# A change to a kernel

A Trainium2 kernel in Tile. Each change is traced through the code before it is run; then its result is given, and at the end why.

## The inputs

From the reference program:

~~~python
D_MODEL = 1024
BATCH = 1
SEQ = 512
DEPTH = 1
CHUNK = 64
D_MIX = D_MODEL
D_MLSTM = D_MIX // 2
N_MLSTM_HEADS = 4
DH_MLSTM = D_MLSTM // N_MLSTM_HEADS
CONV_W = 4
D_GMLP = D_MIX - D_MLSTM
N_GMLP_GROUPS = 8
DG_GMLP = D_GMLP // N_GMLP_GROUPS
GMLP_BLOCK = 128
D_IN = 4 * D_MLSTM + 2 * N_MLSTM_HEADS + 2 * D_GMLP
N_EXPERT_GROUPS = 4
EXPERTS_PER_GROUP = 8
N_EXPERTS = N_EXPERT_GROUPS * EXPERTS_PER_GROUP
TOP_K = 2
D_FF_EXPERT = 512
MOE_BLOCK = 128
EPS = 1e-6
DEPTH_2 = 2
N_MIXERS = 2
N_HGRN_LAYERS = (DEPTH_2 + 1) // 2
N_ATTN_LAYERS = DEPTH_2 // 2
HGRN_EXPAND = 128
HGRN_HEADS = D_MODEL // HGRN_EXPAND
HGRN_KEY_DIM = HGRN_EXPAND
HGRN_VAL_DIM = D_MODEL // HGRN_HEADS
HGRN_QK_WIDTH = HGRN_HEADS * HGRN_KEY_DIM
HGRN_V_WIDTH = HGRN_HEADS * HGRN_VAL_DIM
HGRN_IN_WIDTH = 2 * HGRN_QK_WIDTH + 2 * HGRN_V_WIDTH
HGRN_CHUNK = 64
ATTN_HEAD_DIM = 128
DILATED_GROUPS = ((128, 1), (512, 4), (2048, 16))
HEADS_PER_GROUP = 4
N_GROUPS = len(DILATED_GROUPS)
def setup_inputs(seed=0):
    out = dict(first_inputs(seed))
    for name, value in second_inputs(seed + 1).items():
        if name != "x":
            out[name + "_2"] = value
    return out
def setup_inputs(seed=0):
    import zlib
    import numpy as np
    out = dict(_drawn_inputs(seed))
    spreads = {}
    factors = {'b_igate': 64.0,
     'g_gmlp_v': 128.384,
     'b_spatial': 200.0,
     'b_router_group': 3.001,
     'b_router_expert': 3.042,
     'norm_mix_2': 3.174,
     'norm_ffn_2': 3.084,
     'hgrn_lb_logits_2': 2.816,
     'hgrn_out_norm_2': 4.092,
     'final_norm_2': 7.119}
    for name, (base, spread) in spreads.items():
        noise = np.random.default_rng([zlib.crc32(name.encode()), seed]).standard_normal(out[name].shape)
        drawn = base * np.exp(spread * noise) if base else spread * noise
        out[name] = __import__('jax').numpy.asarray(drawn.astype(out[name].dtype))
    for name, factor in factors.items():
        out[name] = (out[name] * factor).astype(out[name].dtype)
    return out
~~~

## The kernel

This version passes the check below. Parts that the changes do not touch are left out, as marked.

~~~python
from contextlib import ExitStack
import math
import numpy as np
import concourse.bass as bass
import concourse.tile as tile
from concourse import mybir
import concourse._compat as _compat
def _warn_once_fixed(msg, *args, **kwargs):
    pass
_compat.warn_once_per_call_stack = _warn_once_fixed
_compat.log.warn_once_per_call_stack = _warn_once_fixed
FT = mybir.dt.float32
# ... lines 13 to 24 left out
class Kern:
    def __init__(s, tc, a):
        s.tc, s.nc, s.a = tc, tc.nc, a
        s.slot = 0
# ... lines 29 to 51 left out
    def evac_split(s, H, L, src, g=None, eng=None, then=None):
        eng = eng or s.nc.vector
        if g is None:
            return s.nc.scalar.copy(H, src), eng.tensor_sub(L, src, H.bitcast(FT))
# ... lines 56 to 64 left out
    def wload(s, src, parts=None, w=None):
# ... lines 66 to 70 left out
        if tag is None:
            w = []
            for i, nm in enumerate(("wH", "wL")):
                t = s.whl.tile([128, 1024], FR, name=nm)
                t = t.bitcast(FT)
                w.append(t)
# ... lines 77 to 81 left out
        if parts is not None:
            for i in range(2):
                parts[i].append((to[i], src[:, i * 1024:(i + 1) * 1024]))
# ... lines 85 to 114 left out
    def transpose_rows(s, h, i, x, halves=(0, 4)):
        nc = s.nc
        for k in halves:
            ps = s.ps.tile([128, 4, 128], FT, name="aux")
            for kk in range(4):
                nc.tensor.transpose(ps[:, kk, :], h[:, i, (k + kk) * 128:(k + kk + 1) * 128], s.ident)
# ... lines 121 to 165 left out
    def spread(s, rc, pool, then=None):
        ps = s.ps.tile([128, 4, 128], FT, name="aux")
        for i in range(4):
            t = s.nc.tensor.transpose(ps[:, i], rc[:, i:i + 1].to_broadcast([128, 128]), s.ident)
# ... lines 170 to 172 left out
        s.nc.scalar.copy(rb, ps.rearrange("p a b -> p (a b)"))
# ... lines 174 to 187 left out
    def dense(s, units, act, token_major, ks=None, blocks=False, g=None, order=None, pre=None):
        nc = s.nc
        out = []
        for _ in range(4):
            o = s.pm.tile([128, 512], FT, name="mm")
            out.append(o)
# ... lines 194 to 203 left out
        for k, j in order or [(k, j) for k in range(n) for j in range(4)]:
# ... lines 205 to 215 left out
            for p, (l, r) in enumerate(ops):
                s.mms.append(nc.tensor.matmul(out[j], l, r, start=(seen[j] == 0 and p == 0),
# ... lines 218 to 227 left out
    def out_rows(s, h, w, act, k0=0, rc=None):
# ... lines 229 to 231 left out
        for i in range(4):
            js = slice(i * 128, (i + 1) * 128)
            for n in range(2):
                o = s.pm.tile([128, 512], FT, name="mm")
# ... lines 236 to 241 left out
    def out_tiles(s, h, ws, act, rc=None):
        W = [[s.wsplit(w, u) for u in range(2)] for w in ws]
        aH, aL = act
        for i in range(4):
            js = slice(i * 128, (i + 1) * 128)
            for n in range(2):
                o = s.pm.tile([128, 512], FT, name="mm")
# ... lines 249 to 265 left out
def mixer(s, h, later):
# ... lines 267 to 271 left out
    for i in range(4):
        nc.sync.dma_start(h[:, i], a["x"][i * 128:(i + 1) * 128])
        if i in (0, 3):
            Wv.append(s.wload(a["w_in"][len(Wv)]))
# ... lines 276 to 324 left out
    gp = s.pm.tile([128, 512], FT, name="mm")
# ... lines 326 to 350 left out
    for J in range(4):
# ... lines 352 to 360 left out
        nc.tensor.transpose(pc[:, J, :], cb, s.ident[0:4, 0:4])
        nc.tensor.transpose(pc[:, 4 + J, :], M[:, 128 * J:128 * J + 128], s.ident[0:4, 0:4])
        rowA.append(rs)
# ... lines 364 to 368 left out
    for hd in range(4):
        PT = []
        for J in range(4):
# ... lines 372 to 380 left out
            pt = s.wk.tile([128, n], FT, name=f"pt{J}")
            v.scalar_tensor_tensor(pt, S[:, :n], 128.0 ** -0.5, E[:, :n], op0=OP.mult, op1=OP.mult)
            PT.append(pt)
# ... lines 384 to 394 left out
    for i in range(4):
        nc.scalar.activation(vg[:, i], o[i], AF.Gelu_apprx_tanh, scale=rc[:, i:i + 1])
        sq = s.wk.tile([128, 512], FT, name="t2")
        nc.scalar.activation(sq, vg[:, i], AF.Square, accum_out=vss[:, i:i + 1])
    vr = s.rsqrt(vss, 1.0 / 512, 4)
    for i in range(4):
        v.scalar_tensor_tensor(vg[:, i], vg[:, i], vr[:, i:i + 1], gv, op0=OP.mult, op1=OP.mult)
    u = cst.tile([128, 4, 512], FT, name="u")
    o = s.dense(unit_list([s.wload(a["w_in"][10 + i]) for i in range(2)]), x, True, g=g1)
    for i in range(4):
        nc.scalar.activation(u[:, i], o[i], AF.Gelu_apprx_tanh, scale=rc[:, i:i + 1])
    aq = cst.tile([128, 4, 4], FT, name="aq")
    v.tensor_scalar(aq, nq, -1.0, None, op0=OP.mult)
    v.tensor_tensor(aq, aq, nq, op=OP.max)
    v.tensor_tensor(aq, aq, eM, op=OP.max)
    v.reciprocal(aq, aq)
    zss = cst.tile([128, 4, 4], FT, name="zss")
    zz = so
    for i in range(4):
        sq = s.wk.tile([128, 512], FT, name="t2")
        nc.scalar.activation(sq, zz[:, i], AF.Square)
        v.tensor_reduce(zss[:, i], sq.rearrange("p (g c) -> p g c", g=4), axis=AX.X, op=OP.add)
    v.tensor_mul(zss, zss, aq)
    v.tensor_mul(zss, zss, aq)
    zr = s.rsqrt(zss.rearrange("p a b -> p (a b)"), 1.0 / 128, 16)
    v.tensor_mul(zr, zr, aq.rearrange("p a b -> p (a b)"))
    for i in range(4):
        v.tensor_mul(z[:, i], z[:, i], zr[:, 4 * i:4 * i + 4, None].to_broadcast([128, 4, 128]))
    for g in range(8):
        gs = slice(g * 64, (g + 1) * 64)
        mx = s.ps.tile([128, 4, 64], FT, name="aux")
        nc.tensor.matmul(mx, wsp[:, g], vg[:, :, gs], start=True, stop=True)
        v.scalar_tensor_tensor(u[:, :, gs], mx, bs[:, g:g + 1], u[:, :, gs], op0=OP.add, op1=OP.mult)
    gss = cst.tile([128, 4, 8], FT, name="gss")
    for i in range(4):
        sq = s.wk.tile([128, 512], FT, name="t2")
        nc.scalar.activation(sq, u[:, i], AF.Square)
        v.tensor_reduce(gss[:, i], sq.rearrange("p (g c) -> p g c", g=8), axis=AX.X, op=OP.add)
    gr = s.rsqrt(gss.rearrange("p a b -> p (a b)"), 1.0 / 64, 32)
    for i in range(4):
        v.tensor_mul(u[:, i].rearrange("p (g c) -> p g c", g=8), u[:, i].rearrange("p (g c) -> p g c", g=8),
                     gr[:, 8 * i:8 * i + 8, None].to_broadcast([128, 8, 64]))
    def y_T(src, k0):
        for e in range(4):
            ps = s.ps.tile([128, 512], FT, name="aux")
            for i in range(4):
                nc.tensor.transpose(ps[:, i * 128:(i + 1) * 128], src[:, i, e * 128:(e + 1) * 128], s.ident)
            s.evac_split(yT[0][:, k0 + e], yT[1][:, k0 + e], ps, gy[:, k0 + e:k0 + e + 1])
    def out_part(k0):
        for n in range(2):
            s.out_half(h, n, s.wload(a["w_out"][(k0 // 4) * 2 + n]), yT, [k0, k0 + 1, k0 + 2, k0 + 3], tiles=(k0 == 4 and n == 1))
    yT = s.split_x()
    y_T(zz, 0)
    out_part(0)
    y_T(u, 4)
    out_part(4)
def pack_mixer(I):
    c = np.ascontiguousarray
    w = I["w_in"][0]
    def half(cols):
        return c(w[:, cols].reshape(2, 4, 128, 512).transpose(0, 2, 1, 3).reshape(2, 128, 2048))
    order = [slice(1024, 1536), slice(0, 512), slice(512, 1024), slice(1536, 2048), slice(2568, 3080), slice(2056, 2568)]
    d = {}
    d["w_in"] = np.concatenate([half(o) for o in order])
    wif = np.zeros((128, 8, 128), np.float32)
    wif[:, :, 0:4] = w[:, 2048:2052].reshape(8, 128, 4).transpose(1, 0, 2)
    wif[:, :, 32:36] = w[:, 2052:2056].reshape(8, 128, 4).transpose(1, 0, 2)
    d["w_if"] = wif
    d["b_if"] = c(np.stack([I["b_igate"][0], I["b_fgate"][0]], 1))
    d["conv"] = c(I["conv_qk"][0].reshape(4, 8, 128).transpose(2, 1, 0))
    d["g_y"] = c(np.concatenate([I["g_mlstm_out"][0], I["g_gmlp_out"][0]]).reshape(8, 128).T)
    d["g_gmlp_v"] = I["g_gmlp_v"][0]
    d["norm1_g"] = c(I["norm1_g"][0].reshape(8, 128).T)
    d["b_sp"] = c(I["b_spatial"][0].T)
    d["w_sp"] = c(I["w_spatial"][0].transpose(2, 0, 1))
    wo = I["w_out"][0].reshape(2, 4, 128, 2, 512).transpose(0, 3, 2, 1, 4)
    d["w_out"] = c(wo.reshape(4, 128, 2048))
    e = np.zeros((36, 4, 128), np.float32)
    for i in range(4):
        e[i, i] = e[32 + i, i] = 1
# ... lines 475 to 481 stand in the diff
    wr = rt.tile([128, 8, 36], FT, name="wr")
    nc.scalar.dma_start(wr, a["w_rt"])
    brt = rt.tile([128, 36], FT, name="brt")
    nc.scalar.dma_start(brt, bass.AP(tensor=a["b_rt"].tensor, offset=a["b_rt"].offset, ap=[[0, 128], [1, 36]]))
    tab = rt.tile([128, 3, 128], FT, name="tab")
    nc.scalar.dma_start(tab, a["moe_tab"])
    io = rt.tile([128, 512], FT, name="io")
    nc.scalar.dma_start(io, a["iota512"])
    order = rt.tile([128, 2, 128], BF, name="order")
    starts = rt.tile([128, 32], BF, name="starts")
    nc.gpsimd.memset(order[:, 1], 1.0)
    nc.gpsimd.tensor_copy(order[:, 0], tab[:, 2])
    nc.gpsimd.tensor_scalar(starts, tab[:, 0, 0:32], 1.0 / 128, None, op0=OP.mult)
    for k in range(8):
        v.tensor_scalar(wr[:, k], wr[:, k], g2[:, k:k + 1], None, op0=OP.mult)
    nc.gpsimd.memset(s.sd, 0.0)
    nc.gpsimd.tensor_copy(s.sd[:, :, 1], tab[:, 1, 0:4])
    nc.gpsimd.tensor_scalar(s.sd[:, :, 5], tab[:, 1, 0:4], -1024.0, None, op0=OP.add)
    return g2, wr, brt, tab, io, order, starts
def moe(s, h, tables, early):
    nc, a, tc = s.nc, s.a, s.tc
    v = nc.vector
    mo, wk, late, sd = s.mo, s.wk, s.late, s.sd
    g2, wr, brt, tab, io, order, starts = tables
    row = tab[:, 0]
    eid, movable, twice = row[:, 32:64], tab[:, 1, 32:64], tab[:, 1, 64:96]
    strict, ones = order[:, 0], order[:, 1]
    def T(name, *shape, p=128, dt=FT):
        t = mo.tile([p, *shape], dt, name=name)
        return t
    def features(other):
        return (late if other else s.rt).tile([128, 8, 128], FT, name="xg", bufs=1)
    first = [s.pm.tile([128, 4, 128], FT, name="gu", bufs=2) for _ in range(2)]
    rc = s.small.tile([128, 4], FT, name="rc", bufs=2)
    def columns(i):
        xt = features(i == 3)
        if i == 3:
            s.row_scales(h, rc, i)
        pt = []
        for k in (0, 4):
            ps = s.ps.tile([128, 4, 128], FT, name="aux")
            for kk in range(4):
                pt.append(nc.tensor.transpose(ps[:, kk, :], h[:, i, (k + kk) * 128:(k + kk + 1) * 128], s.ident))
            if k and i == 3:
                v.tensor_copy(xt[:, 4:8], ps)
            else:
                nc.scalar.copy(xt[:, k:k + 4], ps)
# ... lines 529 to 535 stand in the diff
    def in_order(*groups):
        for g, n in zip(groups, groups[1:]):
            for m in n:
                s.after(m, g[-1])
    lg, pen, l1 = T("lg", 4, 36), T("pen", 4, 4), T("l1", 4, 32)
    A = T("A", 4, 32, dt=BF)
    E = T("E", 2, 4, 32)
    gm, m1, m2, sm = T("gm", 4), T("m1", 4), T("m2", 4), T("sm", 3, 4)
    gl = lg[:, :, 0:4]
    def choose(i, pl):
        c = slice(i, i + 1)
        def maximum(x, powers, m, e, f):
            v.tensor_reduce(m[:, c], x, axis=AX.X, op=OP.max)
            v.scalar_tensor_tensor(e, x, m[:, c], powers, op0=OP.is_equal, op1=OP.mult, accum_out=sm[:, f, c])
        def first(out, e, f, op):
            v.tensor_scalar(out, e, 2.0, sm[:, f, c], op0=OP.mult, op1=op)
        l, p = l1[:, i], pen[:, i]
        v.scalar_tensor_tensor(lg[:, i], pl, rc[:, c], brt, op0=OP.mult, op1=OP.add)
        maximum(gl[:, i], row[:, 96:100], gm, p, 0)
        first(p, p, 0, OP.is_le)
        v.scalar_tensor_tensor(l.rearrange("p (g e) -> p g e", g=4), p[:, :, None].to_broadcast([128, 4, 8]), -1e30,
                               lg[:, i, 4:36].rearrange("p (g e) -> p g e", g=4), op0=OP.mult, op1=OP.add)
        for r, m in enumerate((m1, m2)):
            e = E[:, r, i]
            maximum(l, row[:, 64:96], m, e, 1 + r)
            first(e, e, 1 + r, OP.is_gt)
            if r == 0:
                v.scalar_tensor_tensor(l, e, -2e30, l, op0=OP.mult, op1=OP.add)
        return v.tensor_add(A[:, i], E[:, 0, i], E[:, 1, i])
    eg, pg, d, q = T("eg", 4, 4), T("pg", 4), T("d", 4), T("q", 4)
    def weigh(then, ranked):
        s.after(v.tensor_tensor(eg, gl, gm[:, :, None].to_broadcast([128, 4, 4]), op=OP.subtract), then)
        s.after(nc.scalar.activation(eg, eg, AF.Exp), ranked)
        s.after(v.tensor_sub(d, m2, m1), then)
        s.after(nc.scalar.activation(d, d, AF.Exp), ranked)
        s.after(nc.scalar.copy(sd[:, :, 0], rc), ranked)
        def rest(then):
            first = wk.tile([128, 4, 32], FT, name="first", tag="pq", bufs=1)
            v.tensor_tensor(first, E[:, 0], eid[:, None, :].to_broadcast([128, 4, 32]), op=OP.mult)
            v.tensor_reduce(sd[:, :, 2], first, axis=AX.X, op=OP.add)
            s.after(v.tensor_reduce(pg, eg, axis=AX.X, op=OP.add), then)
            v.scalar_tensor_tensor(q, d, 1.0, pg, op0=OP.add, op1=OP.mult)
            v.reciprocal(q, q)
            v.tensor_mul(sd[:, :, 4], q, d)
            v.tensor_sub(sd[:, :, 3], q, sd[:, :, 4])
        return rest
    rank = T("rank", 5, 32)
    slot, sq = T("slot", 2, 4), T("sq", 5, 2, 4)
    xs = [T(f"xs{i}", 1024) for i in range(2)]
    for x in xs:
        nc.gpsimd.memset(x, 0.0)
    def onehots():
        return wk.tile([128, 4, 128], FT, name="oh", bufs=2)
    oh = onehots()
    def place(i):
        p = s.pm.tile([128, 2, 32], FT, name="dn", bufs=4)
        for j in range(i + 1):
            t = nc.tensor.matmul(p[:, 0], strict if j == i else ones, A[:, j], start=(j == 0), stop=(j == i))
            s.after(t, s.turned)
        if i == 3:
            for j in range(4):
                nc.tensor.matmul(p[:, 1], ones, A[:, j], start=(j == 0), stop=(j == 3))
        c = nc.scalar.copy(rank[:, i], p[:, 0])
        if i == 3:
            c = nc.scalar.copy(rank[:, 4], p[:, 1])
        for e in range(2):
            r = v.scalar_tensor_tensor(oh[:, i, 64 * e:64 * e + 64], io[:, 0:64], rank[:, i, e:e + 1],
                                       A[:, i, e:e + 1].to_broadcast([128, 64]), op0=OP.is_equal, op1=OP.mult)
        return r, c
    def side_of(oh, then=None):
        ps = s.pm.tile([128, 16], FT, name="dn", bufs=4)
        for i in range(4):
            s.turned = nc.tensor.matmul(ps, oh[:, i], sd[:, i], start=(i == 0), stop=(i == 3))
            if then:
                s.after(s.turned, then)
        k = wk.tile([128, 16], FT, name="kept", bufs=3)
        nc.scalar.copy(k, ps)
        return k
    def at_slots(sl, cols, n):
        oh = onehots()
        for i in range(4):
            for j in range(0, 128, n):
                o = oh[:, i, j:j + n]
                v.tensor_scalar(o, cols, sl[:, 0, i:i + 1], None, op0=OP.is_equal)
                v.scalar_tensor_tensor(o, cols, sl[:, 1, i:i + 1], o, op0=OP.is_equal, op1=OP.add)
        return oh
    def in_pair(p):
        return at_slots(sq[:, p // 4], io[:, 128 * (p % 4):128 * (p % 4) + 128], 128)
    def prepare(p, oh, then):
        side = side_of(oh, then)
        at = wk.tile([128, 1], I32, name="at", bufs=2)
        v.tensor_scalar(at, side[:, 5:6], 1024.0, None, op0=OP.add)
        nc.gpsimd.indirect_dma_start(xs[p % 2], None, s.rows, bass.IndirectOffsetOnAxis(ap=at, axis=0),
                                     bounds_check=511, oob_is_err=False)
        return side
    def pick(i):
        for k in range(8):
            t = nc.tensor.matmul(first[k // 4][:, k % 4], h[:, i, k * 128:(k + 1) * 128], oh[:, i],
                                 start=(i == 0 and k % 4 == 0), stop=(i == 3), skip_group_check=True)
            s.after(t, s.turned)
        s.turned = t
    out = s.mms
    pls, pt, mm = [], [], []
    for i in range(4):
        nc.gpsimd.dma_start(s.rows[i * 128:(i + 1) * 128], h[:, i])
        xt, t = columns(i)
        pt.append(t)
# ... lines 643 to 656 stand in the diff
        key, e0, hit, fl = T("key", 32), T("e0", 1), T("hit", 32), T("fl", 1)
        r = v.scalar_tensor_tensor(key, cn, float(CAP), eid, op0=OP.is_gt, op1=OP.mult)
        s.after(r, last)
        v.tensor_reduce(e0, key, axis=AX.X, op=OP.max)
        v.scalar_tensor_tensor(hit, eid, e0, movable, op0=OP.is_equal, op1=OP.mult, accum_out=fl)
        mv, by = T("mv", 32), T("by", 1)
        v.tensor_scalar(by, e0, -1.0, float(TWICE), op0=OP.mult, op1=OP.add)
        v.scalar_tensor_tensor(mv, twice, fl, hit, op0=OP.mult, op1=OP.subtract)
        v.tensor_scalar(mv, mv, by, -1.0, op0=OP.mult, op1=OP.mult)
        v.tensor_add(mv, eid, mv)
        nb, oe, ob = T("nb", 32), T("oe", 32), T("ob", 32)
        past = wk.tile([128, 32, 512 // CAP - 1], FT, name="past", tag="pq", bufs=1)
        v.tensor_tensor(past, cn[:, :, None].to_broadcast([128, 32, 512 // CAP - 1]),
                        row[:, None, 1:512 // CAP].to_broadcast([128, 32, 512 // CAP - 1]), op=OP.is_gt)
        v.tensor_reduce(nb, past, axis=AX.X, op=OP.add)
        v.tensor_sub(nb, nb, hit)
        v.tensor_tensor_scan(oe, io[:, 1:2].to_broadcast([128, 32]), nb, 0.0, op0=OP.mult, op1=OP.add)
        v.tensor_sub(ob, oe, nb)
        c = T("c", 4, 32)
        g, d1, d2, base = (c[:, k] for k in range(4))
        v.tensor_scalar(d1, ob, float(CAP), -float(NB * CAP), op0=OP.mult, op1=OP.add)
        v.tensor_mul(g, d1, hit)
        v.scalar_tensor_tensor(d2, hit, -float(CAP), g, op0=OP.mult, op1=OP.add)
        v.tensor_sub(d1, d1, g)
        v.tensor_scalar(base, mv, float(CAP), None, op0=OP.mult)
        v.scalar_tensor_tensor(d1, d1, float((NE + NB - 1) * CAP), base, op0=OP.add, op1=OP.subtract)
        x, t1, t2 = rank[:, 0:4], l1, T("t2", 4, 32)
        def wide(y):
            return y[:, None].to_broadcast([128, 4, 32])
        v.scalar_tensor_tensor(t1, x, float(CAP), wide(d1), op0=OP.is_ge, op1=OP.mult)
        v.scalar_tensor_tensor(t2, x, float(2 * CAP), wide(d2), op0=OP.is_ge, op1=OP.mult)
        v.tensor_add(t1, t1, t2)
        v.tensor_add(t1, t1, x)
        v.tensor_add(t1, t1, wide(base))
        q = wk.tile([128, 2, 4, 32], FT, name="pq", tag="pq", bufs=1)
        v.tensor_mul(q, E, t1[:, None].to_broadcast([128, 2, 4, 32]))
        f = wk.tile([128, 2, 4], FT, name="pf", bufs=1)
        v.tensor_reduce(f, q, axis=AX.X, op=OP.add)
        last = v.tensor_tensor(sq, f[:, None].to_broadcast([128, 5, 2, 4]),
                               tab[:, 1, 100:105, None, None].to_broadcast([128, 5, 2, 4]), op=OP.subtract)
        s.after(v.tensor_scalar(slot, f, -float(NE * CAP), None, op0=OP.add), last)
        ei = T("ei", NB + 1 + NE, p=1, dt=I32)
        r = v.tensor_copy(ei[:, NB + 1:], mv[0:1])
        s.after(r, last)
        s.after(v.tensor_copy(ei[:, NB:NB + 1], oe[0:1, 31:32]), last)
        ef = T("ef", NB)
        pairs = T("pairs", 16)
        m2_ = mv.rearrange("p (g b) -> p g b", b=2)
        s.after(v.tensor_copy(pairs[0:64], m2_[0:64, :, 0]), last)
        s.after(v.tensor_copy(pairs[64:128], m2_[64:128, :, 1]), last)
        def blocks(then):
            b1 = late.tile([128, NB, 32], FT, name="b1", tag="ot", bufs=2)
            b2 = late.tile([128, NB, 32], FT, name="b2", tag="ot", bufs=2)
            bb = row[:, 100:100 + NB, None].to_broadcast([128, NB, 32])
            s.after(v.tensor_tensor(b1, ob[:, None, :].to_broadcast([128, NB, 32]), bb, op=OP.is_le), then)
            s.after(v.tensor_tensor(b2, oe[:, None, :].to_broadcast([128, NB, 32]), bb, op=OP.is_gt), then)
            v.tensor_mul(b1, b1, b2)
            v.tensor_tensor(b1, b1, eid[:, None, :].to_broadcast([128, NB, 32]), op=OP.mult)
            v.tensor_reduce(ef, b1, axis=AX.X, op=OP.add)
            v.tensor_copy(ei[:, 0:NB], ef[0:1])
        return ei, ef, mv, pairs, blocks, last
    def aside(side, m, e):
        ax = wk.tile([128, 3], FT, name="ax", bufs=3)
        v.tensor_copy(ax[:m, 0:2], side[:m, 0:2])
        v.scalar_tensor_tensor(ax[:m, 2:3], side[:m, 2:3], e, side[:m, 3:4], op0=OP.is_equal, op1=OP.mult)
        v.tensor_add(ax[:m, 2:3], ax[:m, 2:3], side[:m, 4:5])
        return ax
    def gains(xg, k, ps, m):
        return v.tensor_tensor(xg[:, k:k + 4, :m], ps[:, :, :m], g2[:, k:k + 4, None].to_broadcast([128, 4, m]), op=OP.mult)
    def turn(x, side, e, odd, between):
        xg = features(odd)
        for k in (0, 4):
            ps = s.ps.tile([128, 4, 128], FT, name="aux")
            then = s.turned
            for kk in range(4):
                s.turned = nc.tensor.transpose(ps[:, kk], x[:, (k + kk) * 128:(k + kk + 1) * 128], s.ident)
                s.after(s.turned, then)
            for kk in range(4):
                nc.scalar.activation(xg[:, k + kk], ps[:, kk], AF.Copy, scale=g2[:, k + kk:k + kk + 1])
            if not k:
                r = between()
        return xg, aside(side, 128, e), r
    def prepare_over(oh, then=None):
        side = side_of(oh, then)
        at = wk.tile([128, 1], I32, name="at", bufs=2)
        v.scalar_tensor_tensor(at, side[:, 5:6], 2.0, tab[:, 1, 110:111], op0=OP.mult, op1=OP.add)
        x = wk.tile([128, 512], FT, name="xo", tag="pq", bufs=1)
# ... lines 744 to 749 left out
    def turn_over(x, side, e):
# ... lines 751 to 753 left out
        for k in range(4):
            s.turned = nc.tensor.transpose(ps[:, k], x[:, k * 128:(k + 1) * 128], s.ident)
# ... lines 756 to 759 left out
    def hidden(pg_, pu, ax, m, between=None):
# ... lines 761 to 764 left out
        pt = s.ps.tile([128, 4, 128], FT, name="aux")
        for f in range(4):
            s.turned = nc.tensor.transpose(pt[:, f, :m], sg[:m, f * 128:(f + 1) * 128], s.ident[:m, :m])
# ... lines 768 to 770 left out
        nc.scalar.copy(hT[:, :, :m], pt[:, :, :m])
# ... lines 772 to 779 left out
    def scatter(n, y, ot, m, then=None, add_then=None):
        for i in range(4):
            pc = s.pm.tile([128, 512], FT, name="dn", bufs=4)
# ... lines 783 to 797 left out
    def gate_up():
        return [s.pm.tile([128, 512], FT, name="gu", bufs=2) for _ in range(2)]
    def mlp(cur, W, extra, then, midway):
# ... lines 801 to 819 left out
        for n in range(2):
            pd = s.pm.tile([128, 512], FT, name="dn", bufs=4)
# ... lines 822 to 827 left out
            y.append(weighted(pd, ax, 128))
# ... lines 829 to 837 left out
    def fold_pair(inner):
        if inner:
            return [late.tile([64, 512], FT, name="fold", tag="ot", bufs=2) for _ in range(2)]
        return [s.junk.tile([64, 512], FT, name="fold", tag="junk"), wk.tile([64, 512], FT, name="fold", tag="pq", bufs=1)]
    def fold(ps, t):
        nc.scalar.copy(t, ps[64:128])
        v.tensor_add(t, ps[0:64], t)
        return t
    def half_sums(xg, part, w, t):
        ps = s.pm.tile([128, 512], FT, name="dn", bufs=4)
        for k in range(4):
            for b in range(2):
                m = nc.tensor.matmul(ps[64 * b:64 * b + 64], xg[:, k + 4 * b, :CAP], part(w, b, k),
                                     start=(k == 0), stop=(k == 3))
        return fold(ps, t), m
    def rest(gu, ax, part, inner=False):
        hT, ot = hidden(*gu, ax, CAP, flush)
        room = fold_pair(inner)
        for n in range(2):
            pd = s.pm.tile([128, 512], FT, name="dn", bufs=4)
            for f in range(2):
                for b in range(2):
                    nc.tensor.matmul(pd[64 * b:64 * b + 64], hT[:, f + 2 * b, :CAP], part(2, n, f + 2 * b),
                                     start=(f == 0), stop=(f == 1))
            scatter(n, weighted(fold(pd, room[n]), ax, CAP), ot, CAP)
    def loads(E2):
        W = [([None] * 2, [None] * 2, [None] * 2) for _ in range(2)]
        def load(w, hf, b, e):
            src = a[("w_gate", "w_up", "w_down")[w]][bass.ds(e, 1), hf].rearrange("a p n -> p (a n)")
            W[b][w][hf] = s.wload(src)
        return W, [lambda w=w, hf=hf, b=b, e=e: load(w, hf, b, e)
                   for w in range(3) for hf in range(2) for b, e in enumerate(E2)]
    def overflow_block(it):
        hot = wk.tile([128, NB], FT, name="hot", bufs=1)
        eb = wk.tile([128, 1], FT, name="eb", bufs=1)
        v.scalar_tensor_tensor(hot, row[:, 100:100 + NB], count, ef, op0=OP.is_equal, op1=OP.mult, accum_out=eb)
        v.tensor_scalar(count, count, 1.0, None, op0=OP.add)
        now = wk.tile([128, 2, 4], FT, name="now", bufs=1)
        v.tensor_copy(now, slot)
        v.tensor_scalar(slot, slot, -float(CAP), None, op0=OP.add)
        e = nc.values_load(ei[0:1, bass.ds(it, 1)], engines=(ET.SP,), min_val=0, max_val=NE - 1,
                           skip_runtime_bounds_check_because=why)
        xo, ao = turn_over(*prepare_over(over_slots(now)), eb[0:CAP])
        pieces = []
        def part(w, hf, k):
            t = late.tile([128, 512], FR, name="piece", tag=("yH", "yL")[len(pieces) % 2], bufs=2)
            t = t.bitcast(FT)
            pieces.append(t)
            src = a[("w_gate", "w_up", "w_down")[w]][bass.ds(e, 1), hf].rearrange("a p n -> p (a n)")
            nc.sync.dma_start(t, src[:, k * 512:(k + 1) * 512])
            return t
        room = fold_pair(True)
        rest([half_sums(xo, part, w, room[w])[0] for w in range(2)], ao, part, True)
    def expert(j):
        return nc.values_load(ei[0:1, j:j + 1], engines=(ET.SP,), min_val=0, max_val=NE - 1,
                              skip_runtime_bounds_check_because=why)
    why = "sums of one-hots over the experts"
    ahead = len(s.slots) - 12
    W, ls = loads((0, 1))
    for l in ls:
        l()
    W1, ls = loads((2, 3))
    for l in ls[:ahead]:
        l()
    xg = features(False)
    with tc.high_priority(offset=400):
        for k, ps in enumerate(first):
            gains(xg, 4 * k, ps, 128)
    ei, ef, places, pairs, blocks, last = slots(placed)
    weigh_rest(last)
    count = T("count", 1)
    v.memset(count, 0.0)
    cur = [xg, None]
    oh, oh0 = in_pair(1), oh
    side = None
    extra = nx = xo = s.done = None
    for p in range(16):
        if p == 15:
            s.slots, s.slot = s.slots[:-len(s.own)], s.slot % len(s.slots)
        E2 = nx
        if p < 15:
            nx = [expert(NB + 3 + 2 * p + b) for b in range(2)] if p else (2, 3)
        if p == 1:
            W = W1
            for l in ls[ahead:]:
                l()
        elif p:
# ... lines 925 to 931 stand in the diff
                overflow_block(it)
        over = 2 * p + 2 == TWICE
        if over:
            oh = over_slots(sq[:, 4])
        elif 0 < p < 14:
            oh = in_pair(p + 2)
        def then():
            if p == 15:
                return None, None
            r = turn(xs[(p + 1) % 2], side, pairs[:, p + 1:p + 2], p % 2 == 0,
                     lambda: prepare(p + 2, oh if p else in_pair(2), s.turned) if p < 14 else None)
            return r, turn_over(*xo, places[0:CAP, TWICE:TWICE + 1]) if over else None
        def midway(w, k, t):
            nonlocal side, oh, xo
            if p == 0 and (w, k) == (0, 3):
                cur[1] = aside(side_of(oh0, t), 128, pairs[:, 0:1])
            if p == 0 and (w, k) == (1, 1):
                side = prepare(1, oh, t)
            if p == 2 and (w, k) == (0, 0):
                blocks(s.added)
            if over and (w, k) == (1, 3):
                xo = prepare_over(oh, t)
                oh = in_pair(p + 2)
        cur, x = mlp(cur, W, extra, then, midway)
        if p < 15:
            cur, side = cur[:2], cur[2]
        extra = x
    early()
    flush()
def pack_moe(I):
    c = np.ascontiguousarray
    d = {}
    for n in ("w_gate", "w_up"):
        d[n] = c(I[n][0].reshape(32, 2, 4, 128, 512).transpose(0, 1, 3, 2, 4).reshape(32, 2, 128, 2048))
    d["w_down"] = c(I["w_down"][0].reshape(32, 4, 128, 2, 512).transpose(0, 3, 2, 1, 4).reshape(32, 2, 128, 2048))
    d["w_rt"] = c(np.concatenate([I["w_router_group"][0], I["w_router_expert"][0]], 1).reshape(8, 128, 36).transpose(1, 0, 2))
    d["b_rt"] = np.concatenate([I["b_router_group"][0], I["b_router_expert"][0]])
    d["norm2_g"] = c(I["norm2_g"][0].reshape(8, 128).T)
    t = np.zeros((128, 3, 128), np.float32)
    t[:, 0, 0:32] = 64 * np.arange(32)
    t[:, 0, 32:64] = np.arange(32)
    t[:, 0, 64:96] = 2.0 ** (7 - np.arange(32) % 8)
    t[:, 0, 96:100] = 2.0 ** (3 - np.arange(4))
    t[:, 0, 100:116] = np.arange(16)
    t[:, 1, 0:4] = np.arange(128)[:, None] + 128 * np.arange(4)
    t[:, 1, 36:64] = 1
    t[:, 1, 100:105] = (0, 512, 1024, 1536, (NE + NB) * CAP)
    t[:, 1, 110] = 2048 + np.arange(128) // 64
    t[:, 1, 64 + TWICE] = 1
    t[:, 2] = np.triu(np.ones((128, 128)), 1)
    d["moe_tab"] = t
    d["iota512"] = np.tile(np.arange(512, dtype=np.float32), (128, 1))
    return d
def ffn(s, h, gain, w_in, w_dn):
    nc, v = s.nc, s.nc.vector
    x, rc = s.norm_x(h)
    rb = s.spread(rc, s.hp)
    def up_chunk(c):
        H = s.hp.tile([128, 4, 512], FR, name="hidH", bufs=2)
        L = s.hp.tile([128, 4, 512], FR, name="hidL", bufs=2)
        n = 4 if c < 5 else 2
        sg = s.hp.tile([128, 4, 512], FT, name="sg", bufs=2)
        p = s.dense(unit_list([s.wload(w_in[4 * c + i]) for i in range(2)]), x, False, g=gain)
        for j in range(n):
            v.tensor_mul(sg[:, j], p[j], rb)
            nc.scalar.activation(sg[:, j], sg[:, j], AF.Silu)
        if c < 5:
            u = s.dense(unit_list([s.wload(w_in[4 * c + 2 + i]) for i in range(2)]), x, False, g=gain)
        else:
            u = p[2:]
        for j in range(n):
            v.tensor_mul(sg[:, j], u[j], sg[:, j])
            s.evac_split(H[:, j], L[:, j], sg[:, j])
        return H, L
    def down_chunk(c, hid):
        if c == 4:
            whl, s.whl, s.wbufs = s.whl, s.hp, 4
            s.out_tiles(h, [s.wload(w_dn[2 * c + n]) for n in range(2)], hid, rc)
            s.whl, s.wbufs = whl, 3
        elif c < 5:
# ... lines 1012 to 1041 left out
def hgrn(s, h, gain, x, rc):
    nc, v, a = s.nc, s.nc.vector, s.a
    cst, wk, hp = s.hc, s.wk, s.hp
    lt = cst.tile([128, 3, 8], FT, name="lt")
    nc.scalar.dma_start(lt, a["lb"])
    lm = cst.tile([128, 8], FT, name="lm")
    s.after(v.tensor_tensor(lm, lt[:, 0], lt[:, 1], op=OP.max), s.xdone)
    v.tensor_tensor(lm, lm, lt[:, 2], op=OP.max)
    v.tensor_sub(lt, lt, lm[:, None, :].to_broadcast([128, 3, 8]))
    nc.scalar.activation(lt, lt, AF.Exp)
    ls = cst.tile([128, 8], FT, name="ls")
    v.tensor_add(ls, lt[:, 1], lt[:, 2])
    oml = cst.tile([128, 8], FT, name="oml")
    v.tensor_add(lm, ls, lt[:, 0])
    v.reciprocal(lm, lm)
    lb = cst.tile([128, 8], FT, name="lb")
    v.tensor_mul(lb, lt[:, 0], lm)
# ... lines 1059 to 1068 left out
    for i in range(4):
        t = cst.tile([128, 4, 128], FT, name=f"pair{i}")
        nc.gpsimd.memset(t[64:128, :, 0:64], 0.0)
        pairs.append(t)
    def load(c):
        return [s.wload(a["hgrn_w"][2 * c + i]) for i in range(2)]
    def features(u):
# ... lines 1076 to 1082 left out
        if Y:
            yT.append(finish(Y.pop()))
        hd = []
        for j in range(2):
# ... lines 1087 to 1094 left out
            hd.append([None, kt, None, b])
# ... lines 1096 to 1121 left out
    def scores(q, k, ck, b):
# ... lines 1123 to 1133 left out
        for lv, w in enumerate((1, 2, 4, 8, 16, 32, 64)):
# ... lines 1135 to 1144 left out
            if w == 32:
# ... lines 1146 to 1150 left out
                for p in range(2):
                    rows = slice(64 * p, 64 * p + 32)
                    nc.scalar.copy(A[rows, :, 32:64], ps[rows, :, 32:64])
# ... lines 1154 to 1156 left out
            else:
# ... lines 1158 to 1160 left out
                nc.scalar.copy(P[0:64, :, 64:128], ps[0:64])
                nc.scalar.copy(P[0:64, :, 0:64], A[0:64])
                nc.scalar.copy(P[64:128, :, 64:128], A[64:128])
# ... lines 1164 to 1177 left out
        for p0 in (0, 3):
# ... lines 1179 to 1182 left out
            nc.scalar.copy(C[:, p0:p0 + 3], ps)
# ... lines 1184 to 1189 left out
        for I in range(4):
# ... lines 1191 to 1200 left out
    def finish(Y):
        yT = hp.tile([128, 2, 512], FR, name="hyH", bufs=2), hp.tile([128, 2, 512], FR, name="hyL", bufs=2)
        for j in range(2):
            ps = s.ps.tile([128, 4, 128], FT, name="aux")
            for i in range(4):
                nc.tensor.transpose(ps[:, i], Y[j][:, i], s.ident)
# ... lines 1207 to 1211 left out
    for u in range(4):
# ... lines 1213 to 1218 left out
        Y.append([read(j, S[j], vt, gs, ss) for j in range(2)])
# ... lines 1220 to 1224 left out
def attn(s, h, gain, x, rc):
    nc, v, a = s.nc, s.nc.vector, s.a
    cst, wk, hp = s.hc, s.wk, s.hp
# ... lines 1228 to 1238 left out
    pt = s.ps.tile([128, 4, 128], FT, name="aux")
    for r in range(4):
        nc.tensor.transpose(pt[:, r], rb.rearrange("p (u r) -> p r u", r=4)[:, r], s.ident)
    v.tensor_copy(rp, pt[:, :, 0])
    def rope(ps, dst):
        t = wk.tile([128, 512], FT, name="t2", bufs=s.t2)
        nc.scalar.copy(t[0:64], ps[64:128])
        nc.scalar.copy(t[64:128], ps[0:64])
# ... lines 1247 to 1287 left out
    def turn(g, j, S):
        nk = 2 if g == 0 else 1
        for e in range(nk):
            ps = s.ps.tile([128, 4, 128], FT, name="aux")
            n0 = 1 if (nk == 2 and e == 0) else 0
            for n in range(n0, 4):
                nc.tensor.transpose(ps[:, n], S[:, n, e], s.ident)
            t = hp.tile([128, 4, 128], FT, name="PT", tag="s2", bufs=s.s2)
            nc.scalar.copy(t[:, n0:], ps[:, n0:])
            PT[g, j, e] = t
    for g in range(3):
        qk = []
        for kind in range(2):
            i0 = (kind * 3 + g) * 2
            o = s.dense(unit_list([s.wload(a["attn_w"][i0 + i]) for i in range(2)]), x, False, g=gain)
            for j in range(4):
# ... lines 1304 to 1306 left out
                qk.append(t)
# ... lines 1308 to 1314 left out
    for st, src in (("m", mx), ("l", ls)):
        for g in range(3):
            ps = s.ps.tile([128, 512], FT, name="aux")
            for n in range(4):
                nc.tensor.transpose(ps[0:4, n * 128:(n + 1) * 128], src[:, g, n], s.ident)
            t = hp.tile([4, 512], FT, name="row", tag="s2", bufs=s.s2)
            if g == 0:
                nc.scalar.copy(t, ps[0:4])
            else:
                nc.scalar.copy(t.rearrange("p (u r) -> p r u", r=4), ps[0:4].rearrange("p (r u) -> p r u", r=4))
# ... lines 1325 to 1342 left out
    for g in range(3):
# ... lines 1344 to 1347 left out
        for i in range(4):
            t = hp.tile([128, 512], FT, name="vt", tag="s2", bufs=s.s2)
            nc.scalar.activation(t, o[i], AF.Copy, scale=(rc if g == 0 else rp)[:, i:i + 1])
            vt.append(t)
        V.append(vt)
    for g in range(3):
# ... lines 1354 to 1359 left out
        for j in range(4):
# ... lines 1361 to 1363 left out
            nc.scalar.copy(bc, pb)
# ... lines 1365 to 1381 left out
def pack_blk2(I):
# ... lines 1383 to 1396 left out
    for l in range(2):
# ... lines 1398 to 1401 left out
        ps.append(half(np.concatenate([w[:, 2560:2816], w[:, 5376:5632]], 1)))
        d[f"ffn_w{l}"] = np.concatenate(ps)
        ps = [out(wd[512 * q:512 * q + 512]) for q in range(5)]
        ps.append(rows(wd[2560:]))
# ... lines 1406 to 1436 left out
def build(tc, a, out):
# ... lines 1438 to 1442 left out
    with ExitStack() as top:
        def pool(c, name, bufs=1, **kw):
# ... lines 1445 to 1455 left out
        s.ident = cst.tile([128, 128], FT, name="ident")
        nc.scalar.dma_start(s.ident, a["ident"])
# ... lines 1458 to 1462 left out
        with ExitStack() as c1:
            s.rt = pool(c1, "rt")
            with ExitStack() as c:
                s.slots = own
                s.xp, s.wk, s.mx = pool(c, "xp1"), pool(c, "wk1", 2), pool(c, "mx")
                s.pm, s.ps = pool(c, "pm1", 5, space=PSUM), pool(c, "ps1", 3, space=PSUM)
                rt = []
                mixer(s, h, lambda: rt.append(tables()))
            with ExitStack() as c:
# ... lines 1472 to 1477 left out
                s.pm, s.ps = pool(c, "pm2", space=PSUM), pool(c, "ps2", 2, space=PSUM)
                def early():
# ... lines 1480 to 1484 left out
                    s.first.append(s.wload(a["hgrn_w"][1]))
# ... lines 1486 to 1494 left out
        s.slots = own
        s.slot = 0
        with ExitStack() as c:
            s.xp = pool(c, "xp3")
            s.pm, s.ps = pool(c, "pm3", 5, space=PSUM), pool(c, "ps3", 3, space=PSUM)
# ... lines 1500 to 1514 left out
def pack(inputs):
    I = {k: np.asarray(v) for k, v in inputs.items()}
    d = {"x": np.ascontiguousarray(I["x"][0]), "ident": np.eye(128, dtype=np.float32)}
# ... lines 1518 to 1535 left out
~~~

## The check

Each version is built for the chip and then run in the instruction-level simulator with its race detector on. The run must end, and the outputs must be finite and agree with the reference within bounds. A version can fail by a data race, a semaphore race, a deadlock, NaN or inf, wrong values, a read of memory that it has not written, or a refusal by the build. The simulator fills memory that was never written with NaN and refuses most reads of bytes that still belong to an earlier tile. Tile gives a tile its slot at its first write; tiles of one tag take their slots in the order in which the code first writes them, while other ready work may be reordered; a deadlock over slots is found when the kernel is built. The race detector takes semaphore waits and drains, with what follows from them, as order. Queue order serves between TensorE's matmuls and transposes, except in the row-tile case below; on another engine it does not order a compute instruction's write after an earlier compute instruction's read, whatever the distance. It also counts as data races, when nothing orders them, two engines on one PSUM bank and 32-partition quadrant, reads included; two matmuls from different row tiles of one tiling mode into one bank and quadrant; and two Pool instructions in which different Q7 cores both read or both write the same 16 partitions, the cores being counted from each operand's start partition. A wait on an engine's compute instruction covers its earlier compute instructions. Most reads of SBUF or PSUM bytes last written under another tensor's name are refused, padding included.

## Change 1, to the kernel above

~~~diff
--- before.py
+++ after.py
@@ -475,7 +475,7 @@
     d["sel36"] = e
     return d
 NE, CAP, NB = 32, 64, 16
-TWICE = 22
+TWICE = 14
 def moe_tables(s):
     nc, a, v, rt = s.nc, s.a, s.nc.vector, s.rt
     g2 = s.col(rt, a["norm2_g"], 8, "g2")
@@ -529,7 +529,14 @@
         return xt, pt
     def logits(i, xt):
         pl = s.ps.tile([128, 36], FT, name="aux") if i < 2 else s.pm.tile([128, 36], FT, name="dn", bufs=4)
-        mm = [nc.tensor.matmul(pl, xt[:, k], wr[:, k], start=(k == 0), stop=(k == 7)) for k in range(8)]
+        if i == 2:
+            lt = s.pm.tile([36, 128], FT, name="dn", bufs=4)
+            mm = [nc.tensor.matmul(lt, wr[:, k], xt[:, k], start=(k == 0), stop=(k == 7)) for k in range(8)]
+            lc = wk.tile([36, 128], FT, name="lc", tag="pq", bufs=1)
+            nc.scalar.copy(lc, lt)
+            mm.append(nc.tensor.transpose(pl, lc, s.ident[0:36, 0:36]))
+        else:
+            mm = [nc.tensor.matmul(pl, xt[:, k], wr[:, k], start=(k == 0), stop=(k == 7)) for k in range(8)]
         if i < 3:
             s.row_scales(h, rc, i)
         return pl, mm
@@ -643,14 +650,19 @@
         p, t = logits(i, xt)
         pls.append(p)
         mm.append(t)
-    in_order(out[:24], pt[0], out[24:36], mm[0], out[36:42], pt[1], out[42:], mm[1], pt[2], pt[3], mm[2], mm[3])
+    in_order(out[:24], pt[0], out[24:36], mm[0], pt[1][:4], out[36:42], pt[1][4:], out[42:], mm[1], pt[2], pt[3], mm[2][:8], mm[3][:4], mm[2][8:],
+             mm[3][4:])
     s.turned = mm[3][-1]
     choose(0, pls[0])
-    for i in range(4):
-        placed, ranked = place(i)
-        if i < 3:
-            choose(i + 1, pls[i + 1])
+    choose(1, pls[1])
+    choose(2, pls[2])
+    for i in (0, 2):
+        place(i)
+        placed, ranked = place(i + 1)
+        if not i:
+            choose(3, pls[3])
         pick(i)
+        pick(i + 1)
     weigh_rest = weigh(placed, ranked)
     def slots(last):
         cn = rank[:, 4]
@@ -925,7 +937,7 @@
             W, l_ = loads(E2)
             for l in l_:
                 l()
-        if p == 15:
+        if p == 13:
             flush()
             nrem = nc.values_load(ei[0:1, NB:NB + 1], min_val=0, max_val=NB - 1, skip_runtime_bounds_check_because=why)
             with tc.For_i(0, nrem, 1) as it:
~~~

### Trace

1. The diff, hunk by hunk.
 - `TWICE` goes from 22 to 14. It touches table column `64 + TWICE`, `by`, `places[0:CAP, TWICE:TWICE+1]` and the trip where `over` holds.
 - `logits(2)` gets a new PSUM tile `lt` [36,128] of tag "dn", a new SBUF tile `lc` of tag "pq", a ScalarE copy and a PE transpose into `pl`. `mm[2]` grows to 9 entries.
 - `in_order` splits `pt[1]`, `mm[2]` and `mm[3]`.
 - `choose`, `place` and `pick` are regrouped, touching "dn", `rank`, `oh` and `first`.
 - `flush()` and the overflow loop move from p == 15 to p == 13.

2. `TWICE = 14`. The marker is column 78 of `tab[:, 1]`, inside `twice = tab[:, 1, 64:96]`, clear of columns 100 to 104 and 110. Does the exchange still hold? With a hit at e0, position 14 gets 14 + (e0 - 14) = e0, and position e0 gets e0 + (14 - e0) = 14. With e0 = 14, `mv` is zero before `eid` is added. Experts 0 to 3 are loaded by constant index, and `t[:, 1, 36:64] = 1` keeps them unmovable; 14 is not among them. `over` holds at 2p + 2 = 14, so p = 6, and pair 7 holds positions 14 and 15. p = 6 has the parity of the old p = 10, so `features(p % 2 == 0)` picks the same pool. `in_pair(8)` reads `sq[:, 2]`, in range. This closes.

3. `logits(2)`, operands. `nc.tensor.matmul(lt, wr[:, k], xt[:, k], ...)` has stationary [128,36] and moving [128,128], so the output is [36,128], 512 bytes of one bank. `nc.scalar.copy(lc, lt)` reads PSUM and writes SBUF, all 36 partitions and 128 columns. `transpose(pl, lc, s.ident[0:36, 0:36])` turns [36,128] into [128,36], which is `pl`'s shape. All are fp32, so the Trainium skill's note on paired 2-byte transpose writes does not apply. The values equal the old logits apart from rounding. `lc` is 512 bytes per partition in tag "pq", smaller than the tag's `pq` of 2*4*32*4 = 1024 bytes, and its last reader is the transpose, ahead of the later "pq" tiles. Legal, and every byte is written before it is read.

4. Which "dn" tiles are first written, in code order? `pl` for i = 2 is requested first, but a slot comes with the first write. In `logits(2)`, `lt` is first written by `mm[2][0]`, then `pl2` by `mm[2][8]`, the transpose. In `logits(3)`, `pl3 = s.pm.tile([128, 36], FT, name="dn", bufs=4)` is first written by `mm[3][0]`. The tag order is therefore `lt`, `pl2`, `pl3`, then the four tiles of `place`. Four slots are enough for the first three, so capacity alone raises nothing here.

5. `in_order`, the `pt[1]` part. It calls `s.after(m, g[-1])` for every m of the next group. `pt[1][:4]` writes the first aux tile of `columns(1)` after `mm[0]` wrote `pls[0]`. In code the aux order is two tiles of `columns(0)`, `pls[0]`, two tiles of `columns(1)`, `pls[1]`. The new list gives `pt[0]`, `mm[0]`, `pt[1][:4]`, `pt[1][4:]`, `mm[1]`, the same sequence. How `out` divides into rows lies in left-out lines, and data dependencies on `h[:, 1]` are tracked anyway. No reversal appears here.

6. `in_order`, the tail: `mm[2][:8], mm[3][:4], mm[2][8:], mm[3][4:]`. Is each edge compatible with the order of step 4? The group pairs give:
 - `mm[3][0..3]` each after `mm[2][7]`;
 - `mm[2][8]`, the transpose into `pl2`, after `mm[3][3]`;
 - `mm[3][4..7]` each after `mm[2][8]`.
 `mm[3][0]` is the first write of `pl3`, so `pl3` must be written before `pl2` is. In the code `pl2` is written first, and both belong to one pool and one tag, since `i < 2` alone selects "aux".

7. Follow that by hand. `lt` takes slot 0 at `mm[2][0]`, and `mm[2][0..7]` run. The copy to `lc` runs. The next "dn" tile due for a first write is `pl2`, whose writer waits for `mm[3][3]`. `mm[3][3]` accumulates into the same tile as `mm[3][0]`, which is `pl3`'s first write and must come after `pl2`'s first write in the tag. So `mm[2][8]` waits for `mm[3][3]`, that waits for `mm[3][0]`, and that waits for `pl2`'s turn, which is `mm[2][8]`. Slots 1 to 3 being free does not help, because the turn is missing, not the space. The old list had `mm[2]` whole before `mm[3]`, so it agreed with the tag. The edges come from `s.after`, whose body is left out; its uses show it orders its first argument behind its second.

8. Could another instruction break the ring? `choose(0)`, `choose(1)` and the scalar copies release other tiles, but none of them writes `pl2`. Only the transpose writes it. The ring consists of fixed edges, so no schedule escapes it while tags keep code order.

9. The regrouping, for completeness. `place(0)` takes the fourth "dn" slot, and `place(1)` reuses `lt`'s after the copy. `place(2)` and `place(3)` follow `choose(2)` and `choose(3)`, which free `pl2` and `pl3`. `place(i)` reads `A[:, 0..i]`: `A[:, 3]` is written by `choose(3)` before `place(2)` in code. `pick` still runs i = 0, 1, 2, 3, so `start=(i == 0 and k % 4 == 0)` stays on the first matmul of each bank, as the Trainium skill's PSUM page asks. `placed, ranked` come from `place(3)`. This is sound by itself.

10. The overflow loop at p = 13. `ef` and `ei[:, 0:NB]` are filled by `blocks` at p = 2. `slot` and `count` have no later reader than the loop. `extra` is None, because `over` was at p = 6. Among what is live across the loop are `side` of pair 14 in "kept" (3 buffers, the body takes one), `xs[0]`, which the body does not name, and the register values for p = 14. `oh` of `in_pair(14)` was consumed at p = 12. The current `xg` is in `late`, as at p = 15. Lines of `mlp`, `hidden` and `turn_over` are left out, so the edges on `s.turned` after the loop cannot be followed completely; no printed line shows a fault.

11. Weighing. The arithmetic and the new operands hold, and the moved loop shows nothing wrong. The ring of step 7 is met when the schedule is built, before any instruction runs, and is certain as long as "dn" tiles are first written in code order. The forecast is a deadlock over the order of `pl2` and `pl3`.

Verdict before the run: it deadlocks (chance of passing: 14 in 100).

### Result

The version deadlocked.

~~~text
DeadlockException: Deadlock detected!
Tile raw_2455 (needed by I-2456, InstDMACopy from kernel.py::89) is waiting for a slot of tag 'm0' of pool 'raw2' (bufs=1); all of that tag's slots are held by raw_2200.
Tile raw_2457 (needed by I-2458, InstDMACopy from kernel.py::89) is waiting for a slot of tag 'm1' of pool 'raw2' (bufs=1); all of that tag's slots are held by raw_2202.
Tile raw_2459 (needed by I-2460, InstDMACopy from kernel.py::89) is waiting for a slot of tag 'm2' of pool 'raw2' (bufs=1); all of that tag's slots are held by raw_2204.
Tile raw_2461 (needed by I-2462, InstDMACopy from kernel.py::89) is waiting for a slot of tag 'm3' of pool 'raw2' (bufs=1); all of that tag's slots are held by raw_2206.
Tile raw_2463 (needed by I-2464, InstDMACopy from kernel.py::89) is waiting for a slot of tag 'm4' of pool 'raw2' (bufs=1); all of that tag's slots are held by raw_2208.
Tile raw_2465 (needed by I-2466, InstDMACopy from kernel.py::89) is waiting for a slot of tag 'm5' of pool 'raw2' (bufs=1); all of that tag's slots are held by raw_2210.
Tile raw_2467 (needed by I-2468, InstDMACopy from kernel.py::89) is waiting for a slot of tag 'm6' of pool 'raw2' (bufs=1); all of that tag's slots are held by raw_2212.
If the tiles on a line above must be live at the same time, raise bufs= for their tag or give some of them another tag.
  line 1544, in kernel: with tile.TileContext(nc) as tc:
~~~

## Trying a fix

Step 7 has the fault. Tiles raw_2455 to raw_2467 are weight tiles waiting for `m0` to `m6`; raw_2200 to raw_2212 likely hold expert weights whose matmuls sit behind the stuck transpose. Sharing one "dn" tile between `lt` and `pl` removes the late turn and keeps the interleaving.

~~~diff
--- before.py
+++ after.py
@@ -529,7 +529,7 @@
         return xt, pt
     def logits(i, xt):
-        pl = s.ps.tile([128, 36], FT, name="aux") if i < 2 else s.pm.tile([128, 36], FT, name="dn", bufs=4)
+        pl = s.ps.tile([128, 36], FT, name="aux") if i < 2 else s.pm.tile([128, 164 if i == 2 else 36], FT, name="dn", bufs=4)
         if i == 2:
-            lt = s.pm.tile([36, 128], FT, name="dn", bufs=4)
+            lt, pl = pl[0:36, 0:128], pl[:, 128:164]
             mm = [nc.tensor.matmul(lt, wr[:, k], xt[:, k], start=(k == 0), stop=(k == 7)) for k in range(8)]
             lc = wk.tile([36, 128], FT, name="lc", tag="pq", bufs=1)
~~~

The shared tile is first written by `mm[2][0]`, before `mm[3][0]`, as in the code, so the ring opens. It takes 656 bytes of one 2 KiB bank. The transpose waits for the copy out of `lt`, so clearing the bank's bits harms nothing. The risk is a second fault behind the first, after the moved loop. Chance of passing: 62 in 100.

The patched version passed the check.

The run confirms that with one "dn" tile for both uses the schedule builds and the whole check passes; the patched version was not run on a chip. The patch cures the ring and adds no `s.after` edge. It keeps `mm[3][:4]` ahead of the transpose and gives up only the separate bank for `lt`. The printed `in_order` call could be mended instead. That the 'm0' to 'm6' holders are expert weights is a guess, marked "likely". Line 89 of the kernel, which the report names, is among the left-out lines, so that the waiting tiles are weight tiles is inferred too.

## Why change 1 failed

The deciding rule comes from the check's statement: tiles of one tag are first written in the order in which the code writes them, and it makes no exception for free slots. Before the change, `logits(2)` and `logits(3)` each wrote one "dn" tile, and `in_order` put the whole of `mm[2]` before `mm[3]`. Forced order and tag order therefore agreed.

On a chip. The build stops while the instructions are being ordered, so no program exists and nothing reaches a chip.

The trace in hindsight. The forecast was right, and by the cause that the repair bears out. Steps 6 and 7 decided it. Step 7 leaned on the left-out body of `s.after`, read from its uses; step 5 left open how `out` divides into rows, and step 10 what `mlp`, `hidden` and `turn_over` do around the moved loop. The patched version keeps that loop, the regrouping of step 9 and the new `TWICE` of step 2, and the check passes with them together, though no run tested any of them alone. The trace named no second fault. It did not foresee that the report would name 'raw2' slots and not "dn".

To carry over. When a change adds a tile to a shared tag or alters the forced order of instructions, list the tag's first writes in code order and check that no forced edge, alone or in a chain, puts a later tile's first write ahead of an earlier one's. A deadlock message may name only slots stuck downstream of that ring.
